# A change to a kernel

A Trainium2 kernel in Tile. Each change is traced through the code before it is run; then its result is given, and at the end why.

## The inputs

From the reference program:

~~~python
D_MODEL = 1024
BATCH = 1
SEQ = 2048
DEPTH = 1
GRID_W = 64
CTX_LEN = 256
D_MIX = D_MODEL
F_WIDTH = D_MIX // 4
N_FGROUPS = 4
FGROUP_DIM = F_WIDTH // N_FGROUPS
SSD_WIDTH = D_MIX - F_WIDTH
SSD_HEAD_DIM = 64
SSD_HEADS = SSD_WIDTH // SSD_HEAD_DIM
SSD_GROUPS = 4
HEADS_PER_GROUP = SSD_HEADS // SSD_GROUPS
D_STATE = 128
BC_WIDTH = SSD_GROUPS * D_STATE
CONV_DIM = SSD_WIDTH + 2 * BC_WIDTH
D_CONV = 7
CHUNK = 128
XBC_OFF = F_WIDTH + SSD_WIDTH
IN_WIDTH = XBC_OFF + CONV_DIM + 2 * SSD_HEADS
D_FF = -(-8 * D_MODEL // (3 * 256)) * 256
N_MOD = 6
EPS = 1e-6
kernel_name = 'fourier_ssd_hybrid_prefix_block'
_drawn_inputs = setup_inputs
def setup_inputs(seed: int = 0) -> dict:
    key = jax.random.key(seed)
    ks = jax.random.split(key, 24)
    nrm = lambda k, shape, fan_in: jax.random.normal(k, shape, jnp.float32) * fan_in ** -0.5
    gain = lambda k, n: 1.0 + 0.05 * jax.random.normal(k, (DEPTH, n), jnp.float32)
    dt0 = jnp.exp(jax.random.uniform(ks[10], (DEPTH, 2, SSD_HEADS), jnp.float32)
                  * (math.log(0.1) - math.log(0.001)) + math.log(0.001))
    return {
        'x': jax.random.normal(ks[0], (BATCH, SEQ, D_MODEL), jnp.float32),
        'c': jax.random.normal(ks[1], (BATCH, D_MODEL), jnp.float32),
        'ctx': jax.random.normal(ks[2], (BATCH, CTX_LEN, D_MODEL), jnp.float32),
        'c_ctx': jax.random.normal(ks[3], (D_MODEL,), jnp.float32),
        'w_ada': nrm(ks[4], (DEPTH, D_MODEL, N_MOD * D_MODEL), D_MODEL),
        'b_ada': 0.01 * jax.random.normal(ks[5], (DEPTH, N_MOD * D_MODEL), jnp.float32),
        'g_pre_mix': gain(ks[6], D_MODEL),
        'g_post_mix': gain(ks[7], D_MODEL),
        'g_pre_ffn': gain(ks[8], D_MODEL),
        'g_post_ffn': gain(ks[9], D_MODEL),
        'w_in': nrm(ks[11], (DEPTH, D_MODEL, IN_WIDTH), D_MODEL),
        'conv_w': nrm(ks[12], (DEPTH, CONV_DIM, D_CONV), D_CONV),
        'conv_b': 0.01 * jax.random.normal(ks[13], (DEPTH, CONV_DIM), jnp.float32),
        'dt_bias': dt0 + jnp.log(-jnp.expm1(-dt0)),
        'a_log': jnp.log(jax.random.uniform(ks[14], (DEPTH, 2, SSD_HEADS), jnp.float32, 1.0, 16.0)),
        'd_skip': 1.0 + 0.1 * jax.random.normal(ks[15], (DEPTH, SSD_HEADS), jnp.float32),
        'g_ssd': gain(ks[16], SSD_WIDTH),
        'w_out': nrm(ks[17], (DEPTH, D_MIX, D_MODEL), D_MIX),
        'w_gate': nrm(ks[18], (DEPTH, D_MODEL, D_FF), D_MODEL),
        'w_up': nrm(ks[19], (DEPTH, D_MODEL, D_FF), D_MODEL),
        'w_down': nrm(ks[20], (DEPTH, D_FF, D_MODEL), D_FF),
    }
def setup_inputs(seed=0):
    import zlib
    import numpy as np
    out = dict(_drawn_inputs(seed))
    spreads = {}
    factors = {'ctx': 5.439, 'c_ctx': 3.494, 'b_ada': 3.351, 'conv_b': 8.0, 'd_skip': 27.769}
    for name, (base, spread) in spreads.items():
        noise = np.random.default_rng([zlib.crc32(name.encode()), seed]).standard_normal(out[name].shape)
        drawn = base * np.exp(spread * noise) if base else spread * noise
        out[name] = __import__('jax').numpy.asarray(drawn.astype(out[name].dtype))
    for name, factor in factors.items():
        out[name] = (out[name] * factor).astype(out[name].dtype)
    return out
~~~

## The kernel

This version passes the check below.

~~~python
import math
from contextlib import ExitStack
import numpy as np
import concourse.bass as bass
import concourse.tile as tile
from concourse import mybir
from concourse._compat import with_exitstack
F32 = mybir.dt.float32
F32R = mybir.dt.float32r
BF16 = mybir.dt.bfloat16
I32 = mybir.dt.int32
AF = mybir.ActivationFunctionType
ALU = mybir.AluOpType
PSUM = bass.MemoryType.PSUM
DRAM = bass.MemoryType.DRAM
P = 128
D = 1024
KD = D // P
SEQ = 2048
CTX = 256
NCH = SEQ // P
HALF = 1024
ROW = 64
UF0, Z0, X0, B0, C0, DT0 = 0, 256, 1024, 1792, 2304, 2816
XB, BB, CB, ZB = 6, 4, 4, 6
NH = 12
HD = 64
NG = 4
HPG = 3
GW = HPG * HD
DFF = 2816
NF = DFF // P
EPS = 1e-6
BIG = 3.0e38
def shape_constants():
    i = np.arange(P)
    le = (i[:, None] <= i[None, :]).astype(np.float32)
    ge = np.ascontiguousarray(le.T)
    ident = np.eye(P, dtype=np.float32)
    mask = [np.where(m > 0, np.float32(BIG), np.float32(-BIG)).astype(np.float32) for m in (le, ge)]
    fold = np.zeros((P, 24), np.float32)
    fold[:24] = np.eye(24)
    fold[24:48] = np.eye(24)
    dft1 = np.zeros((2, HD, 2, 2, HD))
    f = np.arange(HD)
    ang = 2 * np.pi * ((f[:, None] * f[None, :]) % HD) / HD
    s = 1.0 / math.sqrt(SEQ * HD)
    for g in range(2):
        dft1[g, :, 0, g, :] = np.cos(ang) * s
        dft1[g, :, 1, g, :] = -np.sin(ang) * s
    dft1 = dft1.reshape(P, 4 * HD).astype(np.float32)
    k_c = np.concatenate([ident, le, ge, mask[0], mask[1], fold, dft1], axis=1)
    n1 = np.arange(P)[:, None, None, None]
    p = np.arange(4)[None, :, None, None]
    q = np.arange(4)[None, None, :, None]
    l1 = np.arange(P)[None, None, None, :]
    a2 = 2 * np.pi * ((n1 * (16 * l1 + p + 4 * q)) % SEQ) / SEQ
    k_f = np.stack([np.cos(a2), np.sin(a2)], axis=3).astype(np.float32)
    return {"k_c": np.ascontiguousarray(k_c), "k_f": np.ascontiguousarray(k_f)}
@with_exitstack
def fourier_ssd_block(ctx, tc, a, dbg=None):
    nc = tc.nc
    V, S, G, T = nc.vector, nc.scalar, nc.gpsimd, nc.tensor
    dma = nc.sync.dma_start
    stop_after = (dbg or {}).get("stop")
    x_d = a["x"].rearrange("b t d -> (b t) d")
    ctx_d = a["ctx"].rearrange("b t d -> (b t) d")
    w_in = a["w_in"].rearrange("l (k p) c -> p (l k) c", p=P)
    w_ada = a["w_ada"].rearrange("l d c -> (l d) c")
    w_out = a["w_out"].rearrange("l d c -> (l d) c")
    w_gate = a["w_gate"].rearrange("l (k p) c -> p (l k) c", p=P)
    w_up = a["w_up"].rearrange("l (k p) c -> p (l k) c", p=P)
    w_down = a["w_down"].rearrange("l d c -> (l d) c")
    out_d = a["out"].rearrange("b t d -> (b t) d")
    cp = ctx.enter_context(tc.tile_pool(name="cp", bufs=1))
    dp = ctx.enter_context(tc.tile_pool(name="dp", bufs=1, space=DRAM))
    pm = ctx.enter_context(tc.tile_pool(name="pm", bufs=2, space=PSUM))
    px = {}
    ap = ctx.enter_context(tc.tile_pool(name="ap", bufs=6))
    wp = ctx.enter_context(tc.tile_pool(name="wp", bufs=2))
    def mm(tag="tx"):
        return (pm if tag == "mm" else px["p"]).tile([P, 2, 512], F32, tag=tag, name=tag)
    def act(dt, w=512):
        return ap.tile([P, KD, w], dt, tag="act", name="act")
    def scratch(name, shape):
        return dp.tile(shape, F32, tag=name, name=name)
    def wsplit(src, shape):
        raw = wp.tile(shape, F32, tag="raw", name="raw", bufs=4)
        dma(raw, src)
        hi = wp.tile(shape, F32R, tag="hi", name="hi")
        S.copy(hi, raw)
        lo = wp.tile(shape, F32R, tag="lo", name="lo")
        V.tensor_tensor(lo, raw, hi.bitcast(F32), op=ALU.subtract)
        return hi, lo
    def rsqrt_cols(pool, ssq, n, scale):
        ms = pool.tile([P, n], F32, tag="rq_ms", name="rq_ms")
        V.tensor_scalar(ms, ssq, scale, EPS, ALU.mult, ALU.add)
        ih = pool.tile([P, n], I32, tag="rq_ih", name="rq_ih")
        V.tensor_scalar(ih, ms.bitcast(I32), 1, None, ALU.logical_shift_right)
        yi = pool.tile([P, n], I32, tag="rq_yi", name="rq_yi")
        V.tensor_scalar(yi, ih, -1, 0x5F3759DF, ALU.mult, ALU.add)
        V.tensor_scalar(ms, ms, -0.5, None, ALU.mult)
        y = yi.bitcast(F32)
        for it in range(3):
            t = pool.tile([P, n], F32, tag="rq_t", name="rq_t")
            V.tensor_tensor(t, y, y, op=ALU.mult)
            V.tensor_tensor(t, t, ms, op=ALU.mult)
            yn = pool.tile([P, n], F32, tag="rq_y", name="rq_y")
            V.scalar_tensor_tensor(yn, t, 1.5, y, ALU.add, ALU.mult)
            y = yn
        return y
    kc = cp.tile([P, 5 * P + 24 + 256], F32, name="kc")
    nc.scalar.dma_start(kc, a["k_c"])
    ident = kc[:, 0:P]
    tri = (kc[:, P : 2 * P], kc[:, 2 * P : 3 * P])
    mask = (kc[:, 3 * P : 4 * P], kc[:, 4 * P : 5 * P])
    fold = kc[0:48, 5 * P : 5 * P + 24]
    dft1 = kc[:, 5 * P + 24 :]
    ones = cp.tile([P, P], F32, name="ones")
    V.memset(ones, 1.0)
    p1s = ExitStack()
    p1 = p1s.enter_context(tc.tile_pool(name="p1", bufs=2))
    px["p"] = p1s.enter_context(tc.tile_pool(name="px1", bufs=2, space=PSUM))
    crow = p1.tile([16, P], F32, tag="v", name="crow")
    dma(crow[0:8, :], a["c"].rearrange("b (k p) -> (b k) p", p=P))
    dma(crow[8:16, :], a["c_ctx"].rearrange("(k p) -> k p", p=P))
    S.activation(crow, crow, AF.Silu)
    pt = mm()
    T.transpose(pt[:, 0, 0:16], crow, ident[0:16, 0:16])
    ccol = cp.tile([P, 16], F32, name="ccol")
    V.tensor_copy(ccol, pt[:, 0, 0:16])
    ccol2 = ccol.rearrange("p (j k) -> p k j", j=2)
    vrow = p1.tile([28, P], F32, tag="v", name="vrow")
    nc.scalar.dma_start(vrow[0:8, :], a["g_pre_mix"].rearrange("l (k p) -> (l k) p", p=P))
    nc.scalar.dma_start(vrow[8:14, :], a["g_ssd"].rearrange("l (k p) -> (l k) p", p=P))
    nc.scalar.dma_start(vrow[14:28, :], a["conv_b"].rearrange("l (k p) -> (l k) p", p=P))
    pt = mm()
    T.transpose(pt[:, 0, 0:28], vrow, ident[0:28, 0:28])
    vcol = cp.tile([P, 28], F32, name="vcol")
    V.tensor_copy(vcol, pt[:, 0, 0:28])
    gpre, gssd, convb = vcol[:, 0:8], vcol[:, 8:14], vcol[:, 14:28]
    convw = cp.tile([P, 14, 7], F32, name="convw")
    nc.scalar.dma_start(convw, a["conv_w"].rearrange("l (j p) k -> p (l j) k", p=P))
    dtb = cp.tile([P, 24], F32, name="dtb")
    nc.scalar.dma_start(dtb, a["dt_bias"].rearrange("l d h -> (l d h)").partition_broadcast(P))
    aneg = cp.tile([P, 24], F32, name="aneg")
    nc.scalar.dma_start(aneg, a["a_log"].rearrange("l d h -> (l d h)").partition_broadcast(P))
    S.activation(aneg, aneg, AF.Exp)
    V.tensor_scalar(aneg, aneg, -1.0, None, ALU.mult)
    dsk = cp.tile([P, NH], F32, name="dsk")
    nc.scalar.dma_start(dsk, a["d_skip"].rearrange("l h -> (l h)").partition_broadcast(P))
    bada = ap.tile([2, 2 * D], F32, name="bada", tag="act")
    nc.scalar.dma_start(bada, a["b_ada"].rearrange("l c -> (l c)")[0 : 2 * D].partition_broadcast(2))
    pa = [mm(), mm()]
    for kb in range(KD):
        wa = ap.tile([P, 2 * D], F32, tag="act", name="wa")
        dma(wa, w_ada[kb * P : (kb + 1) * P, 0 : 2 * D])
        for n in range(4):
            T.matmul(pa[n // 2][0:2, n % 2, :], ccol2[:, kb, :], wa[:, n * 512 : (n + 1) * 512],
                     start=kb == 0, stop=kb == KD - 1)
    mrow = ap.tile([2, 2 * D], F32, name="mrow", tag="act")
    for i in range(2):
        V.tensor_tensor(mrow[:, i * D : (i + 1) * D], pa[i][0:2].rearrange("p a b -> p (a b)"),
                        bada[:, i * D : (i + 1) * D], op=ALU.add)
    pt = mm()
    for j in range(16):
        T.transpose(pt[:, 0, 2 * j : 2 * j + 2], mrow[:, j * P : (j + 1) * P], ident[0:2, 0:2])
    shc = cp.tile([P, 2, 8], F32, name="shc")
    scc = cp.tile([P, 2, 8], F32, name="scc")
    ptv = pt[:, 0, 0:32].rearrange("p (m k s) -> p m s k", m=2, s=2)
    for s in range(2):
        V.tensor_copy(shc[:, s, :], ptv[:, 0, s, :])
        V.scalar_tensor_tensor(scc[:, s, :], ptv[:, 1, s, :], 1.0, gpre, ALU.add, ALU.mult)
    mods_d = [scratch(f"mod{i}", [1, D]) for i in range(4)]
    def ada_steps():
        for i in range(4):
            acc = p1.tile([P, D], F32, tag="adacc", name="adacc", bufs=1)
            for kb in range(KD):
                wa = wp.tile([P, D], F32, tag="raw", name="adaw", bufs=4)
                dma(wa, w_ada[kb * P : (kb + 1) * P, (2 + i) * D : (3 + i) * D])
                if kb == 0:
                    G.tensor_scalar(acc, wa, ccol[:, kb : kb + 1], None, ALU.mult)
                else:
                    G.tensor_scalar(wa, wa, ccol[:, kb : kb + 1], None, ALU.mult)
                    G.tensor_tensor(acc, acc, wa, op=ALU.add)
                yield
            ps = mm()
            for n in range(2):
                T.matmul(ps[0:1, n, :], ones[:, 0:1], acc[:, n * 512 : (n + 1) * 512], start=True, stop=True)
            br = wp.tile([1, D], F32, tag="raw", name="br", bufs=4)
            dma(br, a["b_ada"][:, (2 + i) * D : (3 + i) * D])
            V.tensor_tensor(br, br, ps[0:1].rearrange("p a b -> p (a b)"), op=ALU.add)
            if i != 1:
                gr = wp.tile([1, D], F32, tag="raw", name="gr", bufs=4)
                dma(gr, a[{0: "g_post_mix", 2: "g_pre_ffn", 3: "g_post_ffn"}[i]])
                if i == 2:
                    V.scalar_tensor_tensor(br, br, 1.0, gr, ALU.add, ALU.mult)
                else:
                    V.tensor_tensor(br, br, gr, op=ALU.mult)
            dma(mods_d[i], br)
            yield
    def prep(pool, src, n, hi, lo, scol, shcol, rstd=None, psum=mm):
        w = n * P
        xt = []
        if rstd is None:
            ssq = pool.tile([P, 4], F32, tag="ssq", name="ssq")
        for t in range(n):
            xx = pool.tile([P, D], F32, tag="xt", name="xt", bufs=4)
            dma(xx, src[t] if isinstance(src, list) else src[t * P : (t + 1) * P, :])
            xt.append(xx)
            if rstd is None:
                jk = pool.tile([P, D], BF16, tag="v", name="junk")
                S.activation(jk, xx, AF.Square, accum_out=ssq[:, t : t + 1])
        if rstd is None:
            rstd = rsqrt_cols(pool, ssq[:, 0:n], n, 1.0 / D)
        for t in range(n):
            V.tensor_scalar(xt[t], xt[t], rstd[:, t : t + 1], None, ALU.mult)
        for kp in range(KD // 2):
            ps = psum()
            for kk in range(2):
                k = 2 * kp + kk
                for t in range(n):
                    T.transpose(ps[:, kk, t * P : (t + 1) * P], xt[t][:, k * P : (k + 1) * P], ident)
            for kk in range(2):
                k = 2 * kp + kk
                v = pool.tile([P, 512], F32, tag="v", name="v")
                S.activation(v[:, 0:w], ps[:, kk, 0:w], AF.Identity, bias=shcol[:, k : k + 1], scale=scol[:, k : k + 1])
                V.tensor_copy(hi[:, k, 0:w], v[:, 0:w])
                V.tensor_tensor(lo[:, k, 0:w], v[:, 0:w], hi[:, k, 0:w].bitcast(F32), op=ALU.subtract)
    acs = cp.tile([P, NCH, 24], F32, name="acs")
    eacs = cp.tile([P, NCH, 24], F32, name="eacs")
    dts = cp.tile([P, NCH, 24], F32, name="dts")
    scs = cp.tile([P, NCH + 2, 24], F32, name="scs")
    hdec = cp.tile([P, NCH + 2, 24], F32, name="hdec")
    acs_d = [scratch(f"acsd{h}", [8 * 24, P]) for h in range(2)]
    xtok_d = [scratch(f"xtok{h}", [8 if h < 2 else 2, P, XB * P]) for h in range(3)]
    btok_d = [scratch(f"btok{h}", [8 if h < 2 else 2, P, BB * P]) for h in range(3)]
    bT_d = [scratch(f"bT{h}", [BB, P, HALF]) for h in range(2)]
    cT_d = [scratch(f"cT{h}", [CB, P, HALF]) for h in range(2)]
    szT_d = [scratch(f"szT{h}", [ZB, P, HALF]) for h in range(2)]
    ufT_d = [[scratch(f"ufT{h}{j}", [P, HALF]) for j in range(2)] for h in range(2)]
    fT_d = [scratch(f"fT{j}", [P, SEQ]) for j in range(2)]
    hin_d = [scratch(f"hin{c}", [P, NH * HD]) for c in range(NCH)]
    def project(w, acts):
        hi, lo = w
        ps = mm("mm")
        for i, (xh, xl, n) in enumerate(acts):
            for k in range(KD):
                for j, (wt, xx) in enumerate(((hi, xh), (hi, xl), (lo, xh))):
                    T.matmul(ps[:, i, 0:n], wt[:, k, :], xx[:, k, 0:n],
                             start=k == 0 and j == 0, stop=k == KD - 1 and j == 2)
        return ps.rearrange("p a b -> p (a b)")
    def dt_section(acts, sec):
        nch = 8 if sec < 2 else 2
        c0 = 8 * sec
        n24 = nch * 24
        raw = p1.tile([P, KD, 24], F32, tag="v", name="dtraw")
        dma(raw, w_in[:, :, DT0 : DT0 + 24])
        w48 = p1.tile([P, KD, 48], F32R, tag="w48", name="w48", bufs=1)
        S.copy(w48[:, :, 0:24], raw)
        V.tensor_tensor(w48[:, :, 24:48], raw, w48[:, :, 0:24].bitcast(F32), op=ALU.subtract)
        ps = mm()
        for i, (xh, xl, n) in enumerate(acts):
            for k in range(KD):
                full = (w48[:, k, :], xh[:, k, 0:n], 48)
                part = (w48[:, k, 0:24], xl[:, k, 0:n], 24)
                for j, (wt, xx, m) in enumerate((full, part) if k == 0 else (part, full)):
                    T.matmul(ps[0:m, i, 0:n], wt, xx, start=k == 0 and j == 0, stop=k == KD - 1 and j == 1)
        sb = p1.tile([48, HALF], F32, tag="tok", name="dt_sb")
        S.copy(sb[:, 0 : nch * P], ps[0:48].rearrange("p a b -> p (a b)")[:, 0 : nch * P])
        pt = mm()
        for t in range(nch):
            T.matmul(pt[:, 0, t * 24 : (t + 1) * 24], sb[:, t * P : (t + 1) * P], fold, start=True, stop=True)
        def tl(nm):
            return p1.tile([P, 192], F32, tag="dt_" + nm, name="dt_" + nm, bufs=1)[:, 0:n24]
        def b24(t):
            return t.unsqueeze(1).to_broadcast([P, nch, 24])
        def v3(t):
            return t.rearrange("p (c h) -> p c h", h=24)
        v, u, z, q = tl("v"), tl("u"), tl("z"), tl("q")
        V.tensor_tensor(v3(v), v3(pt[:, 0, 0:n24]), b24(dtb), op=ALU.add)
        V.scalar_tensor_tensor(u, v, -1.0, v, ALU.mult, ALU.max)
        S.activation(u, u, AF.Sigmoid, scale=-1.0)
        V.tensor_scalar(z, u, -1.0, 2.0, ALU.mult, ALU.add)
        V.reciprocal(z, z)
        V.tensor_tensor(z, u, z, op=ALU.mult)
        V.tensor_tensor(u, z, z, op=ALU.mult)
        V.tensor_scalar(q, u, 1.0 / 17, None, ALU.mult)
        for m in (15, 13, 11, 9, 7, 5, 3):
            V.scalar_tensor_tensor(q, q, 1.0 / m, u, ALU.add, ALU.mult)
        V.scalar_tensor_tensor(q, q, 1.0, z, ALU.add, ALU.mult)
        V.tensor_scalar(v, v, 0.0, None, ALU.max)
        if sec < 2:
            dt = dts[:, c0 : c0 + nch, :].rearrange("p c h -> p (c h)")
        else:
            dt = tl("z2")
        V.scalar_tensor_tensor(dt, q, 2.0, v, ALU.mult, ALU.add)
        da = tl("da")
        V.tensor_tensor(v3(da), v3(dt), b24(aneg), op=ALU.mult)
        ps = mm()
        for d in range(2):
            T.matmul(v3(ps[:, 0, 0:n24])[:, :, d * NH : (d + 1) * NH], tri[d], v3(da)[:, :, d * NH : (d + 1) * NH],
                     start=True, stop=True)
        T.matmul(ps[:, 1, 0:n24], ones, da, start=True, stop=True)
        ac = acs[:, c0 : c0 + nch, :].rearrange("p c h -> p (c h)") if sec < 2 else tl("q")
        V.tensor_copy(ac, ps[:, 0, 0:n24])
        V.tensor_tensor(z, ps[:, 1, 0:n24], ac, op=ALU.subtract)
        S.activation(z, z, AF.Exp)
        V.tensor_tensor(scs[:, c0 : c0 + nch, :].rearrange("p c h -> p (c h)"), z, dt, op=ALU.mult)
        S.activation(hdec[:, c0 : c0 + nch, :].rearrange("p c h -> p (c h)"), ps[:, 1, 0:n24], AF.Exp)
        if sec < 2:
            S.activation(eacs[:, c0 : c0 + nch, :].rearrange("p c h -> p (c h)"), ac, AF.Exp)
            pt = mm()
            at = p1.tile([96, 2, P], F32, tag="v", name="dt_at")
            for i in range(2):
                T.transpose(pt[0:96, i, 0:P], ac[:, i * 96 : (i + 1) * 96], ident)
            V.tensor_copy(at, pt[0:96, :, 0:P])
            dma(acs_d[sec].rearrange("(i r) q -> r i q", i=2), at)
    def conv(ps, n, row, j):
        u = p1.tile([P, HALF], F32, tag="u", name="u")[:, 0:n]
        S.copy(u, ps[:, 0:n])
        acc = p1.tile([P, HALF], F32, tag="acc", name="acc")[:, 0:n]
        V.tensor_scalar(acc, u, convw[:, j, 3:4], convb[:, j : j + 1], ALU.mult, ALU.add)
        ur = u.rearrange("p (r c) -> p r c", c=row)
        ar = acc.rearrange("p (r c) -> p r c", c=row)
        for k in (2, 4, 1, 5, 0, 6):
            off = k - 3
            w = row - abs(off)
            o, i = max(0, -off), max(0, off)
            V.scalar_tensor_tensor(ar[:, :, o : o + w], ur[:, :, i : i + w], convw[:, j, k : k + 1],
                                   ar[:, :, o : o + w], ALU.mult, ALU.add)
        S.activation(acc, acc, AF.Silu)
        return acc
    def to_tokens(acc, n, dst, j):
        nt = n // P
        pt = mm()
        ptf = pt.rearrange("p a b -> p (a b)")
        for t in range(nt):
            T.transpose(ptf[:, t * P : (t + 1) * P], acc[:, t * P : (t + 1) * P], ident)
        st = p1.tile([P, HALF], F32, tag="tok", name="tok")[:, 0:n]
        S.copy(st, ptf[:, 0:n])
        dma(dst.rearrange("t p c -> p t c")[:, :, j * P : (j + 1) * P], st.rearrange("p (t c) -> p t c", c=P))
    def column_block(kind, j, sec, ps):
        n = CTX if sec == 2 else HALF
        row = CTX if sec == 2 else ROW
        if kind == "x":
            to_tokens(conv(ps, n, row, j), n, xtok_d[sec], j)
        elif kind == "B":
            acc = conv(ps, n, row, XB + j)
            to_tokens(acc, n, btok_d[sec], j)
            if sec < 2:
                dma(bT_d[sec][j], acc)
        elif kind == "C":
            dma(cT_d[sec][j], conv(ps, n, row, XB + BB + j))
        elif kind == "z":
            sz = p1.tile([P, HALF], F32, tag="tok", name="sz")
            S.activation(sz, ps, AF.Silu)
            dma(szT_d[sec][j], sz)
        elif kind == "u":
            uf = p1.tile([P, HALF], F32, tag="tok", name="uf")
            S.copy(uf, ps)
            dma(ufT_d[sec][j], uf)
    off = {"u": UF0, "z": Z0, "x": X0, "B": B0, "C": C0}
    def wide(ps):
        return ps[:, :, 0 : 2 * GW]
    def wide_sb(t):
        return t.rearrange("p (a b) -> p a b", a=2)
    def hb(t, n=HD):
        return t.unsqueeze(2).to_broadcast([P, t.shape[1], n])
    def heads(t):
        return t.rearrange("p (h e) -> p h e", e=HD)
    def chunk_state(pool, ci, d, xt, bt, h_prev, tag, nb=2, inplace=False):
        xd = pool.tile([P, NH * HD], F32, tag="xd", name="xd")
        V.tensor_tensor(heads(xd), heads(xt), hb(scs[:, ci, d * NH : (d + 1) * NH]), op=ALU.mult)
        ps = mm()
        for g in range(NG):
            T.matmul(ps[:, g // 2, (g % 2) * GW : (g % 2 + 1) * GW], bt[:, g * P : (g + 1) * P],
                     xd[:, g * GW : (g + 1) * GW], start=True, stop=True)
        h = h_prev if inplace else pool.tile([P, NH * HD], F32, tag=tag, name=tag, bufs=nb)
        if h_prev is None:
            V.tensor_copy(wide_sb(h), wide(ps))
        else:
            V.tensor_tensor(heads(h), heads(h_prev), hb(hdec[:, ci, d * NH : (d + 1) * NH]), op=ALU.mult)
            V.tensor_tensor(wide_sb(h), wide(ps), wide_sb(h), op=ALU.add)
        return h
    hstate = {"f": None, "b": None}
    hbfin_d = scratch("hbfin", [P, NH * HD])
    def load_tok(pool, c):
        sec, i = (2, c - NCH) if c >= NCH else divmod(c, 8)
        xt = pool.tile([P, NH * HD], F32, tag="l_x", name="l_x")
        dma(xt, xtok_d[sec][i])
        bt = pool.tile([P, BB * P], F32, tag="l_b", name="l_b")
        dma(bt, btok_d[sec][i])
        return xt, bt
    def scan_context():
        t16 = load_tok(p1, NCH)
        t17 = load_tok(p1, NCH + 1)
        hf = chunk_state(p1, NCH, 0, *t16, None, "h")
        hstate["f"] = chunk_state(p1, NCH + 1, 0, *t17, hf, "h")
        h = chunk_state(p1, NCH + 1, 1, *t17, None, "hc", 1)
        h = chunk_state(p1, NCH, 1, *t16, h, "hc", 1, True)
        dma(hbfin_d, h)
    def scan_forward(c):
        dma(hin_d[c], hstate["f"])
        if c < NCH - 1:
            hstate["f"] = chunk_state(p1, c, 0, *load_tok(p1, c), hstate["f"], "h")
    def butterfly(dst, src, pool):
        s = pool[:, 0:2, :]
        d = pool[:, 2:4, :]
        V.tensor_tensor(s, src[:, 0:2, :], src[:, 2:4, :], op=ALU.add)
        V.tensor_tensor(d, src[:, 0:2, :], src[:, 2:4, :], op=ALU.subtract)
        V.tensor_tensor(dst(0), s[:, 0, :], s[:, 1, :], op=ALU.add)
        V.tensor_tensor(dst(2), s[:, 0, :], s[:, 1, :], op=ALU.subtract)
        re, im = slice(0, P), slice(P, 2 * P)
        V.tensor_tensor(dst(1)[:, re], d[:, 0, re], d[:, 1, im], op=ALU.add)
        V.tensor_tensor(dst(1)[:, im], d[:, 0, im], d[:, 1, re], op=ALU.subtract)
        V.tensor_tensor(dst(3)[:, re], d[:, 0, re], d[:, 1, im], op=ALU.subtract)
        V.tensor_tensor(dst(3)[:, im], d[:, 0, im], d[:, 1, re], op=ALU.add)
    def fourier_steps():
        tt = ap.tile([P, 4, 4, 256], F32, tag="act", name="f_t")
        wk = ap.tile([P, 4, 4, 256], F32, tag="act", name="f_w")
        for fb in range(2):
            uf = wk[:, 0:2].rearrange("p a b c -> p (a b c)")
            for h in range(2):
                dma(uf[:, h * HALF : (h + 1) * HALF], ufT_d[h][fb])
            for j in range(4):
                ps = mm()
                for m in range(4):
                    n2 = 4 * m + j
                    T.matmul(ps[:, m // 2, (m % 2) * 256 : (m % 2 + 1) * 256], uf[:, n2 * P : (n2 + 1) * P], dft1,
                             start=True, stop=True)
                va = wk[:, 2]
                S.copy(va.rearrange("p (a b) c -> p a (b c)", a=2), ps)
                butterfly(lambda p: tt[:, p, j, :], va, wk[:, 3])
                for p in range(1, 4):
                    if j == 0:
                        continue
                    th = -2 * math.pi * j * p / 16
                    cr, ci = math.cos(th), math.sin(th)
                    if j * p == 4:
                        cr = 0.0
                    xx = tt[:, p, j, :]
                    tm = wk[:, 3, 0, :]
                    V.tensor_scalar(tm, xx, cr, None, ALU.mult)
                    tn = wk[:, 3, 1, :]
                    V.tensor_copy(tn, xx)
                    V.scalar_tensor_tensor(xx[:, 0:P], tn[:, P : 2 * P], -ci, tm[:, 0:P], ALU.mult, ALU.add)
                    V.scalar_tensor_tensor(xx[:, P : 2 * P], tn[:, 0:P], ci, tm[:, P : 2 * P], ALU.mult, ALU.add)
                yield
            fo = wk[:, 0:2].rearrange("p a b c -> p (a b c)")
            fov = fo.rearrange("p (l q r) -> p r q l", q=4, r=4)
            for p in range(4):
                kf = p1.tile([P, 4, 2, P], F32, tag="u", name="kf")
                dma(kf, a["k_f"][:, p])
                gg = p1.tile([P, 4, 256], F32, tag="acc", name="gg")
                butterfly(lambda q: gg[:, q, :], tt[:, p], wk[:, 3])
                ps = mm()
                for q in range(4):
                    for i in range(2):
                        T.matmul(ps[:, 0, q * P : (q + 1) * P], gg[:, q, i * P : (i + 1) * P], kf[:, q, i, :],
                                 start=i == 0, stop=i == 1)
                S.copy(fov[:, p], ps[:, 0, :].rearrange("p (q l) -> p q l", q=4))
                yield
            dma(fT_d[fb], fo)
    blocks = []
    for sec in (2, 0, 1):
        blocks.append(("dt", 0, sec))
        blocks += [("B", j, sec) for j in range(BB)] + [("x", j, sec) for j in range(XB)]
        if sec == 0:
            blocks += [("C", j, sec) for j in range(CB)] + [("u", j, sec) for j in range(2)]
            blocks += [("z", j, sec) for j in range(ZB)]
        elif sec == 1:
            blocks += [("u", j, sec) for j in range(2)] + [("C", j, sec) for j in range(CB)]
            blocks += [("z", j, sec) for j in range(ZB)]
    def prep_section(sec, i):
        n = 2 if sec == 2 else 4
        src = ctx_d if sec == 2 else x_d[sec * HALF + i * 512 : sec * HALF + (i + 1) * 512]
        s = 1 if sec == 2 else 0
        hi, lo = act(F32R), act(F32R)
        prep(p1, src, n, hi, lo, scc[:, s, :], shc[:, s, :])
        return hi, lo, n * P
    ada = ada_steps()
    fnet = None
    acts = {2: [prep_section(2, 0)]}
    acts[0] = [prep_section(0, 0)]
    wq = {}
    def want(bi):
        if bi < len(blocks) and bi not in wq and blocks[bi][0] != "dt":
            kind, j, sec = blocks[bi]
            c0 = off[kind] + j * P
            wq[bi] = wsplit(w_in[:, :, c0 : c0 + P], [P, KD, P])
    scan_todo = []
    for bi, (kind, j, sec) in enumerate(blocks):
        for l in range(3):
            want(bi + l)
        if kind == "dt":
            if sec == 0:
                acts[0].append(prep_section(0, 1))
                scan_todo.append(scan_context)
            if sec == 1:
                acts[1].append(prep_section(1, 1))
                scan_todo += [lambda c=c: scan_forward(c) for c in range(8)]
            dt_section(acts[sec], sec)
            continue
        if sec == 0 and kind == "z" and j == 3:
            acts[1] = [prep_section(1, 0)]
        ps = project(wq.pop(bi), acts[sec])
        column_block(kind, j, sec, ps)
        next(ada, None)
        if sec == 1 and kind == "u" and j == 1:
            fnet = fourier_steps()
        if fnet is not None:
            next(fnet, None)
            next(fnet, None)
        if sec == 1 and kind == "x" and j == XB - 1:
            scan_todo += [lambda c=c: scan_forward(c) for c in range(8, NCH)]
        for _ in range(2):
            if scan_todo:
                scan_todo.pop(0)()
    for _ in ada:
        pass
    for _ in fnet:
        pass
    for f in scan_todo:
        f()
    p1s.close()
    if stop_after == 1:
        for nm, t in (("xtok0", xtok_d[0]), ("btok1", btok_d[1]), ("bT1", bT_d[1]), ("cT0", cT_d[0]), ("szT1", szT_d[1]),
                      ("fT0", fT_d[0]), ("fT1", fT_d[1]), ("hin0", hin_d[0]), ("hin15", hin_d[15]), ("hbfin", hbfin_d),
                      ("mod0", mods_d[0]), ("mod2", mods_d[2]), ("acsd1", acs_d[1])):
            if nm in a:
                dma(a[nm], t)
        for nm, t in (("dts", dts), ("scs", scs), ("eacs", eacs), ("hdec", hdec)):
            dma(a[nm], t)
        return
    x2_d = [scratch(f"x2{c}", [P, D]) for c in range(NCH)]
    ssq3 = cp.tile([P, NCH], F32, name="ssq3")
    p2s = ExitStack()
    p2 = p2s.enter_context(tc.tile_pool(name="p2", bufs=2))
    py = p2s.enter_context(tc.tile_pool(name="py", bufs=1, space=PSUM))
    pa_ = p2s.enter_context(tc.tile_pool(name="pa", bufs=2, space=PSUM))
    def bank():
        return pa_.tile([P, 512], F32, tag="a", name="a")
    wo_hi, wo_lo = [act(F32R) for _ in range(2)], [act(F32R) for _ in range(2)]
    for k in range(KD):
        raw = wp.tile([P, D], F32, tag="raw", name="wo", bufs=4)
        dma(raw, w_out[k * P : (k + 1) * P, :])
        if k >= 2:
            S.activation(raw, raw, AF.Copy, scale=gssd[:, k - 2 : k - 1])
        for n in range(2):
            rn = raw[:, n * 512 : (n + 1) * 512]
            S.copy(wo_hi[n][:, k, :], rn)
            V.tensor_tensor(wo_lo[n][:, k, :], rn, wo_hi[n][:, k, :].bitcast(F32), op=ALU.subtract)
    gmix = p2.tile([P, D], F32, name="gmix", bufs=1)
    dma(gmix, mods_d[0].rearrange("a d -> (a d)").partition_broadcast(P))
    h_b = p2.tile([P, NH * HD], F32, tag="h_b", name="h_b")
    dma(h_b, hbfin_d)
    hs = {"b": h_b}
    def chunk_a(c):
        s, i = divmod(c, 8)
        cs = slice(i * P, (i + 1) * P)
        xt, bt = load_tok(p2, c)
        hf = p2.tile([P, NH * HD], F32, tag="l_h", name="l_h", bufs=1)
        dma(hf, hin_d[c])
        bT = p2.tile([P, BB, P], F32, tag="l_bT", name="l_bT")
        dma(bT, bT_d[s].rearrange("g n q -> n g q")[:, :, cs])
        cT = p2.tile([P, CB, P], F32, tag="l_cT", name="l_cT")
        dma(cT, cT_d[s].rearrange("g n q -> n g q")[:, :, cs])
        sz = p2.tile([P, ZB, P], F32, tag="l_sz", name="l_sz")
        dma(sz, szT_d[s].rearrange("j f q -> f j q")[:, :, cs])
        fch = p2.tile([P, 2, P], F32, tag="l_f", name="l_f")
        for j in range(2):
            dma(fch[:, j, :], fT_d[j][:, c * P : (c + 1) * P])
        xr = wp.tile([P, D], F32, tag="raw", name="xr", bufs=4)
        dma(xr, x_d[c * P : (c + 1) * P, :])
        ps = bank()
        for g in range(NG):
            T.matmul(ps[:, g * P : (g + 1) * P], bT[:, g, :], cT[:, g, :], start=True, stop=True)
        sc = p2.tile([P, NG, P], F32, tag="sc", name="sc")
        S.copy(sc.rearrange("p g q -> p (g q)"), ps)
        offs = []
        for d, h in ((0, hf), (1, hs["b"])):
            t = p2.tile([P, NH * HD], F32, tag=f"off{d}", name=f"off{d}", bufs=2 - d)
            for hh in range(2):
                ps = bank()
                for gg in range(2):
                    g = 2 * hh + gg
                    T.matmul(ps[:, gg * GW : (gg + 1) * GW], cT[:, g, :], h[:, g * GW : (g + 1) * GW],
                             start=True, stop=True)
                e0 = d * NH + hh * 6
                V.tensor_tensor(heads(t[:, hh * 2 * GW : (hh + 1) * 2 * GW]), heads(ps[:, 0 : 2 * GW]),
                                hb(eacs[:, c, e0 : e0 + 6]), op=ALU.mult)
            offs.append(t)
        xs = p2.tile([P, NH * HD], F32, tag="xs", name="xs")
        G.tensor_tensor(heads(xs), heads(xt), hb(dsk), op=ALU.mult)
        G.tensor_tensor(offs[0], offs[0], offs[1], op=ALU.add)
        G.tensor_tensor(offs[0], offs[0], xs, op=ALU.add)
        if c > 0:
            xd = p2.tile([P, NH * HD], F32, tag="xs", name="xd")
            G.tensor_tensor(heads(xd), heads(xt), hb(scs[:, c, NH:]), op=ALU.mult)
            h = p2.tile([P, NH * HD], F32, tag="h_b", name="h_b")
            G.tensor_tensor(heads(h), heads(hs["b"]), hb(hdec[:, c, NH:]), op=ALU.mult)
            for hh in range(2):
                ps = bank()
                for gg in range(2):
                    g = 2 * hh + gg
                    T.matmul(ps[:, gg * GW : (gg + 1) * GW], bt[:, g * P : (g + 1) * P], xd[:, g * GW : (g + 1) * GW],
                             start=True, stop=True)
                hv = h[:, hh * 2 * GW : (hh + 1) * 2 * GW]
                V.tensor_tensor(hv, hv, ps[:, 0 : 2 * GW], op=ALU.add)
            hs["b"] = h
        return xt, sc, offs[0], sz, fch, xr
    def chunk_b(c, xt, sc, off, sz, fch, xr):
        s, i = divmod(c, 8)
        yT = py.tile([P, 2, 512], F32, tag="y", name="y").rearrange("p a b -> p (a b)")
        for j in range(XB):
            T.matmul(yT[:, j * P : (j + 1) * P], off[:, j * P : (j + 1) * P], ident, start=j % 4 == 0, stop=False)
        av = acs_d[s][i * 24 : (i + 1) * 24].rearrange("(d h) q -> d h q", d=2)
        for g in range(NG):
            ab = p2.tile([P, 2, HPG, P], F32, tag="ab", name="ab", bufs=3)
            for d in range(2):
                dma(ab[:, d], av[d, g * HPG : (g + 1) * HPG].partition_broadcast(P))
            for d in range(2):
                for r in range(HPG):
                    e = d * NH + g * HPG + r
                    V.scalar_tensor_tensor(ab[:, d, r, :], ab[:, d, r, :], acs[:, c, e : e + 1], mask[d],
                                           ALU.subtract, ALU.min)
            S.activation(ab, ab, AF.Exp)
            w = p2.tile([P, HPG, P], F32, tag="w", name="w")
            for r in range(HPG):
                e = g * HPG + r
                S.activation(ab[:, 1, r, :], ab[:, 1, r, :], AF.Copy, scale=dts[:, c, NH + e : NH + e + 1])
                V.scalar_tensor_tensor(w[:, r, :], ab[:, 0, r, :], dts[:, c, e : e + 1], ab[:, 1, r, :],
                                       ALU.mult, ALU.add)
            V.tensor_tensor(w, w, sc[:, g, :].unsqueeze(1).to_broadcast([P, HPG, P]), op=ALU.mult)
            for r in range(HPG):
                h = g * HPG + r
                T.matmul(yT[(h % 2) * HD : (h % 2 + 1) * HD, (h // 2) * P : (h // 2 + 1) * P],
                         xt[:, h * HD : (h + 1) * HD], w[:, r, :], start=False, stop=h in (6, 7, NH - 2, NH - 1))
        yg = p2.tile([P, ZB, P], F32, tag="yg", name="yg")
        V.tensor_tensor(yg.rearrange("p j q -> p (j q)"), yT[:, 0 : ZB * P], sz.rearrange("p j q -> p (j q)"), op=ALU.mult)
        yh = wp.tile([P, KD, P], F32R, tag="hi", name="yh")
        yl = wp.tile([P, KD, P], F32R, tag="lo", name="yl")
        S.copy(yh[:, 2:, :], yg)
        V.tensor_tensor(yl[:, 2:, :], yg, yh[:, 2:, :].bitcast(F32), op=ALU.subtract)
        S.copy(yh[:, 0:2, :], fch)
        V.tensor_tensor(yl[:, 0:2, :], fch, yh[:, 0:2, :].bitcast(F32), op=ALU.subtract)
        sq = p2.tile([P, ZB, P], F32, tag="sq", name="sq", bufs=1)
        S.activation(sq, yg, AF.Square)
        V.tensor_tensor(sq[:, 0:3], sq[:, 0:3], sq[:, 3:6], op=ALU.add)
        V.tensor_tensor(sq[:, 0], sq[:, 0], sq[:, 1], op=ALU.add)
        sm = p2.tile([P, P], F32, tag="sm", name="sm")
        V.tensor_tensor(sm, sq[:, 0], sq[:, 2], op=ALU.add)
        return yh, yl, sm, xr
    def out_mm(ps, yh, yl, ks):
        for n in range(2):
            for k in ks:
                for j, (a_, w_) in enumerate(((yh, wo_hi[n]), (yl, wo_hi[n]), (yh, wo_lo[n]))):
                    T.matmul(ps[:, n, :], a_[:, k, :], w_[:, k, :], start=k == ks[0] and j == 0,
                             stop=k == ks[-1] and j == 2)
        return ps.rearrange("p a b -> p (a b)")
    def chunk_c(c, yh, yl, sm, xr):
        pf = out_mm(mm("mm"), yh, yl, (0, 1))
        o = wp.tile([P, D], F32, tag="raw", name="o", bufs=4)
        S.copy(o, pf)
        ps = bank()
        T.matmul(ps[:, 0:1], sm, ones[:, 0:1], start=True, stop=True)
        rs = rsqrt_cols(p2, ps[:, 0:1], 1, 1.0 / (NH * HD))
        pyo = out_mm(mm("mm"), yh, yl, range(2, KD))
        V.scalar_tensor_tensor(o, pyo, rs, o, ALU.mult, ALU.add)
        jk = p2.tile([P, D], BF16, tag="w", name="jk")
        sq = p2.tile([P, 1], F32, tag="sq1", name="sq1")
        S.activation(jk, o, AF.Square, accum_out=sq)
        rs = rsqrt_cols(p2, sq, 1, 1.0 / D)
        V.scalar_tensor_tensor(o, o, rs, gmix, ALU.mult, ALU.mult)
        G.tensor_tensor(xr, xr, o, op=ALU.add)
        S.activation(jk, xr, AF.Square, accum_out=ssq3[:, c : c + 1])
        dma(x2_d[c], xr)
    pend = chunk_a(NCH - 1)
    for c in range(NCH - 1, -1, -1):
        cur = pend
        if c > 0:
            pend = chunk_a(c - 1)
        chunk_c(c, *chunk_b(c, *cur))
    p2s.close()
    if stop_after == 2:
        for c in range(NCH):
            dma(a["x2"][c], x2_d[c])
        return
    p3s = ExitStack()
    p3 = p3s.enter_context(tc.tile_pool(name="p3", bufs=2))
    pac = p3s.enter_context(tc.tile_pool(name="pac", bufs=2, space=PSUM))
    def fmm(which):
        return (pm if which == 0 else pac).tile([P, 2, 512], F32, tag="mm", name="fmm")
    gffn = p3.tile([P, D], F32, name="gffn", bufs=1)
    dma(gffn, mods_d[3].rearrange("a d -> (a d)").partition_broadcast(P))
    mcol = p3.tile([P, 16], F32, name="mcol", bufs=1)
    mr = p3.tile([16, P], F32, name="mr", bufs=1)
    dma(mr[0:8, :], mods_d[1].rearrange("a (k p) -> (a k) p", p=P))
    dma(mr[8:16, :], mods_d[2].rearrange("a (k p) -> (a k) p", p=P))
    pt = fmm(1)
    T.transpose(pt[:, 0, 0:16], mr, ident[0:16, 0:16])
    V.tensor_copy(mcol, pt[:, 0, 0:16])
    def ffn_prep(b, which):
        px["p"] = None
        hi, lo = act(F32R), act(F32R)
        rstd = rsqrt_cols(p3, ssq3[:, 4 * b : 4 * b + 4], 4, 1.0 / D)
        prep(p3, [x2_d[4 * b + t] for t in range(4)], 4, hi, lo, mcol[:, 8:16], mcol[:, 0:8], rstd, lambda: fmm(which))
        return hi, lo
    def ffn(b, xh, xl, gu, nxt):
        hh = [act(F32R) for _ in range(3)]
        hl = [act(F32R)] + [p3.tile([P, KD, 512], F32R, tag="actx", name="actx") for _ in range(2)]
        for f in range(NF):
            ps = fmm(gu)
            for i, wsrc in enumerate((w_gate, w_up)):
                whi, wlo = wsplit(wsrc[:, :, f * P : (f + 1) * P], [P, KD, P])
                for k in range(KD):
                    for j, (wt, xx) in enumerate(((whi, xh), (whi, xl), (wlo, xh))):
                        T.matmul(ps[:, i, :], wt[:, k, :], xx[:, k, :], start=k == 0 and j == 0, stop=k == KD - 1 and j == 2)
            sg = p3.tile([P, 512], F32, tag="sg", name="sg")
            S.activation(sg, ps[:, 0, :], AF.Silu)
            V.tensor_tensor(sg, ps[:, 1, :], sg, op=ALU.mult)
            th, tl_ = hh[f // 8][:, f % 8, :], hl[f // 8][:, f % 8, :]
            S.copy(th, sg)
            V.tensor_tensor(tl_, sg, th.bitcast(F32), op=ALU.subtract)
        os_ = [p3.tile([P, D], F32, tag="fo", name="fo", bufs=4) for _ in range(4)]
        sq = p3.tile([P, 4, 2], F32, tag="fsq", name="fsq")
        res = None
        for n in range(2):
            which = gu if n else 1 - gu
            acc = [fmm(which) for _ in range(2)]
            for fp in range(NF // 2):
                src = w_down[2 * fp * P : 2 * (fp + 1) * P, n * 512 : (n + 1) * 512]
                whi, wlo = wsplit(src.rearrange("(f p) c -> p f c", p=P), [P, 2, 512])
                for ff in range(2):
                    f = 2 * fp + ff
                    for t in range(4):
                        for j, (hx, wt) in enumerate(((hh, whi), (hl, whi), (hh, wlo))):
                            T.matmul(acc[t // 2][:, t % 2, :], hx[f // 8][:, f % 8, t * P : (t + 1) * P], wt[:, ff, :],
                                     start=f == 0 and j == 0, stop=f == NF - 1 and j == 2)
            for t in range(4):
                ot = os_[t][:, n * 512 : (n + 1) * 512]
                V.tensor_copy(ot, acc[t // 2][:, t % 2, :])
                jk = p3.tile([P, 512], BF16, tag="fjk", name="fjk")
                S.activation(jk, ot, AF.Square, accum_out=sq[:, t, n : n + 1])
            if n == 0:
                res = nxt()
        ss = p3.tile([P, 4], F32, tag="fss", name="fss")
        V.tensor_tensor(ss, sq[:, :, 0], sq[:, :, 1], op=ALU.add)
        rs = rsqrt_cols(p3, ss, 4, 1.0 / D)
        for t in range(4):
            x2 = p3.tile([P, D], F32, tag="xt", name="fx", bufs=4)
            dma(x2, x2_d[4 * b + t])
            V.scalar_tensor_tensor(os_[t], os_[t], rs[:, t : t + 1], gffn, ALU.mult, ALU.mult)
            V.tensor_tensor(os_[t], os_[t], x2, op=ALU.add)
            dma(out_d[(4 * b + t) * P : (4 * b + t + 1) * P, :], os_[t])
        return res
    order = [3, 2, 1, 0]
    gu = 0
    cur = ffn_prep(order[0], 1)
    for n, b in enumerate(order):
        nxt = (lambda: ffn_prep(order[n + 1], 1 - gu)) if n < 3 else (lambda: None)
        cur = ffn(b, *cur, gu, nxt)
        gu = 1 - gu
    p3s.close()
_INS = ["x", "c", "ctx", "c_ctx", "w_ada", "b_ada", "g_pre_mix", "g_post_mix", "g_pre_ffn", "g_post_ffn", "w_in",
        "conv_w", "conv_b", "dt_bias", "a_log", "d_skip", "g_ssd", "w_out", "w_gate", "w_up", "w_down"]
def kernel(**inputs):
    import concourse.bacc as _bacc
    from concourse.bass_utils import run_bass_kernel_spmd as _run
    nc = _bacc.Bacc("TRN2", target_bir_lowering=False, num_devices=1, dynamic_dma_scratch_size=1024)
    arrays, args = {}, {}
    consts = shape_constants()
    for name in _INS + list(consts):
        arr = np.ascontiguousarray(consts[name] if name in consts else inputs[name])
        arrays[f"in_{name}_dram"] = arr
        args[name] = nc.dram_tensor(f"in_{name}_dram", arr.shape, mybir.dt.from_np(arr.dtype), kind="ExternalInput").ap()
    args["out"] = nc.dram_tensor("out_0_dram", (1, SEQ, D), F32, kind="ExternalOutput").ap()
    with tile.TileContext(nc) as tc:
        fourier_ssd_block(tc, args)
    r = _run(nc, [arrays], core_ids=[0])
    return r.results[0]["out_0_dram"]
~~~

## The check

Each version is built for the chip and then run in the instruction-level simulator with its race detector on. The run must end, and the outputs must be finite and agree with the reference within bounds. A version can fail by a data race, a semaphore race, a deadlock, NaN or inf, wrong values, a read of memory that it has not written, or a refusal by the build. The simulator fills memory that was never written with NaN and refuses most reads of bytes that still belong to an earlier tile. Tile gives a tile its slot at its first write; tiles of one tag take their slots in the order in which the code first writes them, while other ready work may be reordered; a deadlock over slots is found when the kernel is built. The race detector takes semaphore waits and drains, with what follows from them, as order. Queue order serves between TensorE's matmuls and transposes, except in the row-tile case below; on another engine it does not order a compute instruction's write after an earlier compute instruction's read, whatever the distance. It also counts as data races, when nothing orders them, two engines on one PSUM bank and 32-partition quadrant, reads included; two matmuls from different row tiles of one tiling mode into one bank and quadrant; and two Pool instructions in which different Q7 cores both read or both write the same 16 partitions, the cores being counted from each operand's start partition. A wait on an engine's compute instruction covers its earlier compute instructions. Most reads of SBUF or PSUM bytes last written under another tensor's name are refused, padding included.

## Change 1, to the kernel above

~~~diff
--- before.py
+++ after.py
@@ -113,7 +113,7 @@
     nc.scalar.dma_start(kc, a["k_c"])
     ident = kc[:, 0:P]
     tri = (kc[:, P : 2 * P], kc[:, 2 * P : 3 * P])
-    mask = (kc[:, 3 * P : 4 * P], kc[:, 4 * P : 5 * P])
+    mask = kc[:, 3 * P : 5 * P].rearrange("p (d q) -> p d q", d=2)
     fold = kc[0:48, 5 * P : 5 * P + 24]
     dft1 = kc[:, 5 * P + 24 :]
     ones = cp.tile([P, P], F32, name="ones")
@@ -227,9 +227,8 @@
                 S.activation(v[:, 0:w], ps[:, kk, 0:w], AF.Identity, bias=shcol[:, k : k + 1], scale=scol[:, k : k + 1])
                 V.tensor_copy(hi[:, k, 0:w], v[:, 0:w])
                 V.tensor_tensor(lo[:, k, 0:w], v[:, 0:w], hi[:, k, 0:w].bitcast(F32), op=ALU.subtract)
-    acs = cp.tile([P, NCH, 24], F32, name="acs")
+    lda = cp.tile([P, NCH, 24], F32, name="lda")
     eacs = cp.tile([P, NCH, 24], F32, name="eacs")
-    dts = cp.tile([P, NCH, 24], F32, name="dts")
     scs = cp.tile([P, NCH + 2, 24], F32, name="scs")
     hdec = cp.tile([P, NCH + 2, 24], F32, name="hdec")
     acs_d = [scratch(f"acsd{h}", [8 * 24, P]) for h in range(2)]
@@ -290,10 +289,7 @@
             V.scalar_tensor_tensor(q, q, 1.0 / m, u, ALU.add, ALU.mult)
         V.scalar_tensor_tensor(q, q, 1.0, z, ALU.add, ALU.mult)
         V.tensor_scalar(v, v, 0.0, None, ALU.max)
-        if sec < 2:
-            dt = dts[:, c0 : c0 + nch, :].rearrange("p c h -> p (c h)")
-        else:
-            dt = tl("z2")
+        dt = tl("z2")
         V.scalar_tensor_tensor(dt, q, 2.0, v, ALU.mult, ALU.add)
         da = tl("da")
         V.tensor_tensor(v3(da), v3(dt), b24(aneg), op=ALU.mult)
@@ -302,7 +298,7 @@
             T.matmul(v3(ps[:, 0, 0:n24])[:, :, d * NH : (d + 1) * NH], tri[d], v3(da)[:, :, d * NH : (d + 1) * NH],
                      start=True, stop=True)
         T.matmul(ps[:, 1, 0:n24], ones, da, start=True, stop=True)
-        ac = acs[:, c0 : c0 + nch, :].rearrange("p c h -> p (c h)") if sec < 2 else tl("q")
+        ac = tl("q")
         V.tensor_copy(ac, ps[:, 0, 0:n24])
         V.tensor_tensor(z, ps[:, 1, 0:n24], ac, op=ALU.subtract)
         S.activation(z, z, AF.Exp)
@@ -310,6 +306,9 @@
         S.activation(hdec[:, c0 : c0 + nch, :].rearrange("p c h -> p (c h)"), ps[:, 1, 0:n24], AF.Exp)
         if sec < 2:
             S.activation(eacs[:, c0 : c0 + nch, :].rearrange("p c h -> p (c h)"), ac, AF.Exp)
+            V.tensor_scalar(u, dt, 1.2e-38, None, ALU.max)
+            S.activation(u, u, AF.Ln)
+            V.tensor_tensor(lda[:, c0 : c0 + nch, :].rearrange("p c h -> p (c h)"), u, ac, op=ALU.subtract)
             pt = mm()
             at = p1.tile([96, 2, P], F32, tag="v", name="dt_at")
             for i in range(2):
@@ -530,15 +529,15 @@
                       ("mod0", mods_d[0]), ("mod2", mods_d[2]), ("acsd1", acs_d[1])):
             if nm in a:
                 dma(a[nm], t)
-        for nm, t in (("dts", dts), ("scs", scs), ("eacs", eacs), ("hdec", hdec)):
+        for nm, t in (("scs", scs), ("eacs", eacs), ("hdec", hdec)):
             dma(a[nm], t)
         return
     x2_d = [scratch(f"x2{c}", [P, D]) for c in range(NCH)]
     ssq3 = cp.tile([P, NCH], F32, name="ssq3")
     p2s = ExitStack()
-    p2 = p2s.enter_context(tc.tile_pool(name="p2", bufs=2))
-    py = p2s.enter_context(tc.tile_pool(name="py", bufs=1, space=PSUM))
-    pa_ = p2s.enter_context(tc.tile_pool(name="pa", bufs=2, space=PSUM))
+    p2 = p2s.enter_context(tc.tile_pool(name="p2", bufs=2, reuse_waits="tile"))
+    py = p2s.enter_context(tc.tile_pool(name="py", bufs=1, space=PSUM, reuse_waits="tile"))
+    pa_ = p2s.enter_context(tc.tile_pool(name="pa", bufs=2, space=PSUM, reuse_waits="tile"))
     def bank():
         return pa_.tile([P, 512], F32, tag="a", name="a")
     wo_hi, wo_lo = [act(F32R) for _ in range(2)], [act(F32R) for _ in range(2)]
@@ -620,18 +619,13 @@
             ab = p2.tile([P, 2, HPG, P], F32, tag="ab", name="ab", bufs=3)
             for d in range(2):
                 dma(ab[:, d], av[d, g * HPG : (g + 1) * HPG].partition_broadcast(P))
+            V.tensor_tensor(ab, ab, mask.unsqueeze(2).to_broadcast([P, 2, HPG, P]), op=ALU.min)
             for d in range(2):
                 for r in range(HPG):
                     e = d * NH + g * HPG + r
-                    V.scalar_tensor_tensor(ab[:, d, r, :], ab[:, d, r, :], acs[:, c, e : e + 1], mask[d],
-                                           ALU.subtract, ALU.min)
-            S.activation(ab, ab, AF.Exp)
+                    S.activation(ab[:, d, r, :], ab[:, d, r, :], AF.Exp, bias=lda[:, c, e : e + 1])
             w = p2.tile([P, HPG, P], F32, tag="w", name="w")
-            for r in range(HPG):
-                e = g * HPG + r
-                S.activation(ab[:, 1, r, :], ab[:, 1, r, :], AF.Copy, scale=dts[:, c, NH + e : NH + e + 1])
-                V.scalar_tensor_tensor(w[:, r, :], ab[:, 0, r, :], dts[:, c, e : e + 1], ab[:, 1, r, :],
-                                       ALU.mult, ALU.add)
+            V.tensor_tensor(w, ab[:, 0], ab[:, 1], op=ALU.add)
             V.tensor_tensor(w, w, sc[:, g, :].unsqueeze(1).to_broadcast([P, HPG, P]), op=ALU.mult)
             for r in range(HPG):
                 h = g * HPG + r
@@ -668,7 +662,7 @@
         rs = rsqrt_cols(p2, ps[:, 0:1], 1, 1.0 / (NH * HD))
         pyo = out_mm(mm("mm"), yh, yl, range(2, KD))
         V.scalar_tensor_tensor(o, pyo, rs, o, ALU.mult, ALU.add)
-        jk = p2.tile([P, D], BF16, tag="w", name="jk")
+        jk = p2.tile([P, D], BF16, tag="jk", name="jk", bufs=1)
         sq = p2.tile([P, 1], F32, tag="sq1", name="sq1")
         S.activation(jk, o, AF.Square, accum_out=sq)
         rs = rsqrt_cols(p2, sq, 1, 1.0 / D)
@@ -688,8 +682,8 @@
             dma(a["x2"][c], x2_d[c])
         return
     p3s = ExitStack()
-    p3 = p3s.enter_context(tc.tile_pool(name="p3", bufs=2))
-    pac = p3s.enter_context(tc.tile_pool(name="pac", bufs=2, space=PSUM))
+    p3 = p3s.enter_context(tc.tile_pool(name="p3", bufs=2, reuse_waits="tile"))
+    pac = p3s.enter_context(tc.tile_pool(name="pac", bufs=2, space=PSUM, reuse_waits="tile"))
     def fmm(which):
         return (pm if which == 0 else pac).tile([P, 2, 512], F32, tag="mm", name="fmm")
     gffn = p3.tile([P, D], F32, name="gffn", bufs=1)
~~~

### Trace

1. Hunks in order.
- `mask` turns from a pair of [P,P] views into one [P,2,P] view of `kc` columns 384..639.
- `acs` is renamed `lda`, and `dts` goes (16·24·4 = 1536 bytes in `cp`).
- In `dt_section`, `dt` is always `tl("z2")` and `ac` is always `tl("q")`.
- Three new instructions form `lda` from `u`, `dt` and `ac`.
- The debug list drops `dts`.
- `p2`, `py` and `pa_` gain `reuse_waits="tile"`.
- `chunk_b` gets one broadcast `min`, six `Exp` with bias `lda`, and one add into `w`.
- `jk` moves from tag `w` to tag `jk`, bufs=1.
- `p3` and `pac` gain `reuse_waits="tile"`.

2. Mask view. `kc[:, 3*P:5*P].rearrange("p (d q) -> p d q", d=2)` gives d=0 at columns 384..511, the old `mask[0]`, and d=1 at 512..639, the old `mask[1]`. The bytes come from the `kc` load under the name `kc`. The only use of the kernel's `mask` is in `chunk_b`, and that use is rewritten, so no tuple indexing is left over.

3. Are any reads of `acs` or `dts` left? The old reads were the `dt` and `ac` assignments, the debug list, and the two `scalar_tensor_tensor` and `Copy` operands in `chunk_b`. All of these are replaced. `acs_d` is a separate name, still allocated and still written from `at`.

4. Slots in `dt_section`. Section order is 2, 0, 1. Tag `dt_q` has bufs=1. The first `tl("q")` is the polynomial `q`. Its last read is `V.scalar_tensor_tensor(dt, q, 2.0, v, ...)`. The second `tl("q")` is first written by `V.tensor_copy(ac, ps[:, 0, 0:n24])`, later in program order and dependent on `da`, which depends on `dt`. Does it wait on a holder that needs it? No: the old `q` is finished once `dt` exists. The next section's `q` then waits for the readers of `ac`: the `z` subtract and, after section 0, also the transposes, the `lda` subtract and `eacs`. None of those needs anything from the next section. No cycle arises.

5. Tag `dt_z2` was already allocated in section 2, [P,192] with bufs=1, so there is no added space. Readers of `dt` are `da`, `scs` and the new `V.tensor_scalar(u, dt, 1.2e-38, None, ALU.max)`. In section 0, n24 = 192 fills the whole slot. In section 2, n24 = 48 and only those columns are touched. All reads are of the written range.

6. `u` is reused. Its last earlier readers are the q loop, which multiplies by `u`. The new write is on VectorE, then `S.activation(u, u, AF.Ln)`, then a VectorE subtract. `u` is one live tile, so the RAW, WAR and WAW dependencies are tracked and waits are issued. The `z` tile holds separate data. `ac` is SBUF and `lda` is SBUF, so the subtract's operands are legal, all from partition 0.

7. Is `Ln` safe? `v` was clamped at 0 and `q` is a non-negative log1p series, so dt ≥ 0. The floor 1.2e-38 lies above the smallest normal, 1.175e-38, so the log is about −87 and finite. `dt_bias` puts ordinary dt near 1e-3 to 0.1, with logs from −7 to about 1. The Trainium skill (ScalarE: Activation LUTs) says a function absent from the active set gives wrong results, but that the back end places the loads. `Ln` is a listed function.

8. `lda` coverage. Section 0 writes chunks 0..7 and section 1 writes 8..15, 24 columns each, which is all of [P,16,24]. `chunk_b` starts at c=15 with e up to 23, in bounds. Section 2 writes none, and no chunk reads index 16 or 17.

9. Algebra. Before: exp(min(A_q − A_k, M))·dt_k. Now: exp(min(A_q, M) + ln dt_k − A_k). Where M = +3e38, min leaves A_q, and the result is dt_k·exp(A_q − A_k). Where M = −3e38, the bias is some hundreds at most and vanishes against it: exp gives 0, and the sum does not overflow to NaN. Forward d=0 valid entries have k ≤ q, so A_q − A_k ≤ 0, and the exponent is at most ln dt. For d=1, `tri[1]` and `mask[1]` keep their pairing, so the exponent is bounded too.

10. Does rounding suffer? `ln dt − A_k` is rounded once in fp32 at magnitude of hundreds, an error near 3e-5 at the worst. A_q itself already carries rounding of that size, and strongly decayed entries are the small ones. Both sides still come from the same `ac`, through an exact identity transpose, so A_k and A_q match. No large cancellation error is added.

11. Indices for g=0: d=0 uses e = 0,1,2 and d=1 uses e = 12,13,14. For g=3 they are 9..11 and 21..23. The old code multiplied d=0 by `dts[e]` and d=1 by `dts[NH+e]`. The new bias carries the same columns. `w = ab[:,0] + ab[:,1]` then equals the old sum of two scaled parts, shape [P,3,P].

12. Is the `min` legal? `ab` is [P,2,3,128] contiguous. `mask.unsqueeze(2)` is [P,2,1,128], broadcast with step 0 to [P,2,3,128]: three free dimensions of steps 128, 0, 1. The Trainium skill (DVE scalar operands) gives the tensor-tensor form three 3-D patterns, and an operand's partitions stand apart in dim 0. Three free dimensions fit. The output equals in0 element for element, so in-place is consistent. Both SBUF inputs start in quadrant 0.

13. Ordering of `ab`. Both DMAs write `ab[:,0]` and `ab[:,1]`, and the `min` reads the whole tile, so it waits for both. Six `Exp` follow on ScalarE, each in place over a disjoint 128-column block, and the add waits for them. The next load into that slot (bufs=3) waits for the tile's release, whose last reader is now the add on VectorE. The bias is [P,1] fp32 in SBUF, legal.

14. Tag `jk`. Within `chunk_c`, `jk` is written by `Square(o)`, then by `Square(xr)`; nothing reads it. The write-write pair is tracked as one tile. The next chunk's `jk` waits for this second write, which depends on `xr` and `o` of an earlier chunk. That is a forward chain, so no deadlock. Tag `w` now has only `w` tiles, each released after its matmuls, with one fewer cross dependence.

15. Space: tag `w` falls from 2048·2 to 1536·2, and `jk` adds 2048, so `p2` grows by 1024 bytes. `cp` falls by 1536. Peak in phase 2 is 512 bytes lower, and phases 1 and 3 are 1536 bytes lower. The kernel before fits, and no phase's total grows.

16. `reuse_waits="tile"` is a builder option whose lines are not printed. By its name it changes which accesses a new pool's tiles wait for when they reuse a released pool's bytes. PSUM shapes and banks stay the same: `pm` 4, `py` 2, `pa` 2, total 8. If reuse waits on every accessor of the earlier tile, reads and writes of `yT`, bank tiles and `ab` remain ordered. Nothing printed shows a lost wait.

17. Weighing. No fault is certain on the printed lines. The riskiest new access is the six biased `Exp` on `ab` with `lda`; it is closed by `V.tensor_tensor(lda[...], u, ac, op=ALU.subtract)` for both sections and by the masked value of −3e38 dominating any bias. The remaining doubt is the unseen pool option. The forecast is a pass.

Verdict before the run: it passes the check (chance of passing: 85 in 100).

### Result

The version passed the check.

## Why change 1 passed

A near version produced NaN or inf:

~~~text
NonfiniteError: dt.float32@ab_5539_set+256:[[768, 128], [1, 128]]_acted has 2862 nonfinite elements, 17.46826171875%
~~~

From that version to this one:

~~~diff
--- before.py
+++ after.py
@@ -38,5 +38,5 @@
     ge = np.ascontiguousarray(le.T)
     ident = np.eye(P, dtype=np.float32)
-    mask = [np.where(m > 0, np.float32(BIG), np.float32(0.0)).astype(np.float32) for m in (le, ge)]
+    mask = [np.where(m > 0, np.float32(BIG), np.float32(-BIG)).astype(np.float32) for m in (le, ge)]
     fold = np.zeros((P, 24), np.float32)
     fold[:24] = np.eye(24)
@@ -620,9 +620,9 @@
             for d in range(2):
                 dma(ab[:, d], av[d, g * HPG : (g + 1) * HPG].partition_broadcast(P))
+            V.tensor_tensor(ab, ab, mask.unsqueeze(2).to_broadcast([P, 2, HPG, P]), op=ALU.min)
             for d in range(2):
                 for r in range(HPG):
                     e = d * NH + g * HPG + r
                     S.activation(ab[:, d, r, :], ab[:, d, r, :], AF.Exp, bias=lda[:, c, e : e + 1])
-            V.tensor_tensor(ab, ab, mask.unsqueeze(2).to_broadcast([P, 2, HPG, P]), op=ALU.min)
             w = p2.tile([P, HPG, P], F32, tag="w", name="w")
             V.tensor_tensor(w, ab[:, 0], ab[:, 1], op=ALU.add)
~~~

The exponent is now finished inside the Exp, where the bias is added, so an entry outside the valid triangle can overflow if it is not clamped first. For d=0 and k > q, `A_q − A_k` is positive because `da` is negative, and Exp of it plus ln dt can exceed the fp32 range. The line that prevents this is `V.tensor_tensor(ab, ab, mask..., op=ALU.min)`, placed before the six `S.activation(..., AF.Exp, bias=lda[...])`. With −BIG at the masked entries, the Exp input stays near −3e38 and gives 0. On valid entries min against +BIG leaves `A_q`, and the exponent is ln dt plus a sum that is not positive.

The near version ran Exp first and applied the min afterwards, with 0.0 in the mask. The message names `ab` at element offset 256, row length 768, 128 columns, which is d=0, r=2, with suffix `_acted`. That fits an Exp output: 2862 of 16384 elements, 17.468%. The later min would have turned +inf into 0, but the check refuses inf on the way. The constant and the order belong together: 0.0 suits a min after Exp, −BIG a min before it. The rule comes from the message and the check's text, the overflow from the code. Neither version was run on a chip.

The trace in hindsight. The forecast was right. Step 9 decided it: with M = −3e38 "exp gives 0", and valid entries keep an exponent of at most ln dt. Step 7 is false where it pairs "dt near 1e-3 to 0.1" with "logs from −7 to about 1": ln 0.1 is −2.3, and a log of 1 needs dt near 2.7, which only the projected term added to `dtb` can supply. The bound "some hundreds at most" in step 9 is an estimate, harmless beside 3e38. Step 12 guessed that the partition dimension is not counted in the 3-D pattern, and step 16 rested on the unprinted `reuse_waits="tile"`. The pass settles both for the build and the simulator only. The bytes in step 15 and the 8 banks in step 16 recount correctly.

To carry over. When a per-partition subtraction moves into the bias of an Exp, check that masked entries are clamped before the Exp and that the mask constant suits that position, since a clamp afterwards still leaves inf in the tile on the way.
